# A change to a kernel

A Trainium2 kernel in Tile for eight cores. Each change is traced through the code before it is run; then its result is given, and at the end why.

## The inputs

From the reference program:

~~~python
D_MODEL = 2048
BATCH = 1
SEQ = 256
DEPTH = 1
CTX_LEN = 256
GRID_W = 64
EPS = 1e-6
N_MOD = 6
CONV_DIM = 2048
CONV_WIDTH = 31
DN_HEADS = 16
DN_DK = 128
DN_DV = 128
DN_QK = DN_HEADS * DN_DK
DN_V = DN_HEADS * DN_DV
SHORT_CONV = 5
CHUNK = 64
PEER_HEADS = 8
PEER_KEYS = 128
PEER_EXPERTS = PEER_KEYS * PEER_KEYS
PEER_QDIM = 256
PEER_HALF = PEER_QDIM // 2
PEER_TOPK = 16
PEER_BLOCK = 128
COL_GLU = 2 * CONV_DIM
COL_QKV = 2 * DN_QK + DN_V
COL_Z = DN_V
COL_AB = 4 * DN_HEADS
COL_BR = 2 * D_MODEL
IN_COLS = COL_GLU + COL_QKV + COL_Z + COL_AB + COL_BR
kernel_name = 'hybrid_conv_gdn_peer_prefix_dit'
_drawn_inputs = setup_float32
def setup_float32(seed: int = 0) -> dict:
    key = jax.random.key(0)
    ks = jax.random.split(key, 28)
    f32 = jnp.float32
    D = D_MODEL
    def nrm(k, shape, scale):
        return jax.random.normal(k, shape, f32) * scale
    dt = jnp.exp(jax.random.uniform(ks[14], (DEPTH, 2, DN_HEADS), f32,
                                    float(np.log(1e-3)), float(np.log(1e-1))))
    return {
        'x': nrm(ks[0], (BATCH, SEQ, D), 1.0),
        'c': nrm(ks[1], (BATCH, D), 1.0),
        'ctx': nrm(ks[2], (BATCH, CTX_LEN, D), 1.0),
        'c_ctx': nrm(ks[3], (D,), 1.0),
        'w_mod': nrm(ks[4], (DEPTH, D, N_MOD * D), 0.5 * D ** -0.5),
        'b_mod': nrm(ks[5], (DEPTH, N_MOD * D), 0.02),
        'norm1_g': 1.0 + nrm(ks[6], (DEPTH, D), 0.05),
        'norm2_g': 1.0 + nrm(ks[7], (DEPTH, D), 0.05),
        'w_in': nrm(ks[8], (DEPTH, D, IN_COLS), D ** -0.5),
        'conv_w': nrm(ks[9], (DEPTH, CONV_WIDTH, CONV_DIM), CONV_WIDTH ** -0.5),
        'conv_b': nrm(ks[10], (DEPTH, CONV_DIM), 0.02),
        'conv_ln_g': 1.0 + nrm(ks[11], (DEPTH, CONV_DIM), 0.05),
        'conv_ln_b': nrm(ks[12], (DEPTH, CONV_DIM), 0.02),
        'w_conv_out': nrm(ks[13], (DEPTH, CONV_DIM, D), CONV_DIM ** -0.5),
        'dn_short_w': nrm(ks[15], (DEPTH, SHORT_CONV, COL_QKV), SHORT_CONV ** -0.5),
        'dn_a_log': jnp.log(jax.random.uniform(ks[16], (DEPTH, 2, DN_HEADS), f32, 1.0, 16.0)),
        'dn_dt_bias': dt + jnp.log(-jnp.expm1(-dt)),
        'dn_norm_g': 1.0 + nrm(ks[17], (DEPTH, DN_DV), 0.05),
        'w_dn_out': nrm(ks[18], (DEPTH, DN_V, D), DN_V ** -0.5),
        'w_out': nrm(ks[19], (DEPTH, D, D), D ** -0.5),
        'peer_w_q': nrm(ks[20], (DEPTH, D, PEER_HEADS * PEER_QDIM), D ** -0.5),
        'peer_key1': nrm(ks[21], (DEPTH, PEER_HEADS, PEER_KEYS, PEER_HALF), PEER_HALF ** -0.5),
        'peer_key2': nrm(ks[22], (DEPTH, PEER_HEADS, PEER_KEYS, PEER_HALF), PEER_HALF ** -0.5),
        'peer_u': nrm(ks[23], (DEPTH, PEER_EXPERTS, D), D ** -0.5),
        'peer_v': nrm(ks[24], (DEPTH, PEER_EXPERTS, D), PEER_HEADS ** -0.5),
        'final_g': 1.0 + nrm(ks[25], (D,), 0.05),
    }
def setup_float32(seed=0):
    import zlib
    import numpy as np
    out = dict(_drawn_inputs(seed))
    spreads = {}
    factors = {'ctx': 3.62,
     'c_ctx': 5.771,
     'b_mod': 3.448,
     'norm1_g': 4.549,
     'norm2_g': 15.256,
     'conv_b': 37.259,
     'conv_ln_g': 40.247,
     'conv_ln_b': 64.0,
     'dn_norm_g': 7.417}
    for name, (base, spread) in spreads.items():
        noise = np.random.default_rng([zlib.crc32(name.encode()), seed]).standard_normal(out[name].shape)
        drawn = base * np.exp(spread * noise) if base else spread * noise
        out[name] = jnp.asarray(drawn.astype(out[name].dtype))
    for name, factor in factors.items():
        out[name] = (out[name] * factor).astype(out[name].dtype)
    return out
def setup_inputs():
    return {k: jnp.asarray(v).astype(jnp.bfloat16) for k, v in setup_float32(0).items()}
~~~

## The kernel

This version passes the check below. Parts that the changes do not touch are left out, as marked.

~~~python
import numpy as np
import ml_dtypes
import concourse.bass as bass
from concourse import mybir
from concourse.kernels.custom_comms.mesh import (
    tile_mesh_allgather_device,
    tile_mesh_alltoall_device,
)
BF = mybir.dt.bfloat16
F32 = mybir.dt.float32
U16 = mybir.dt.uint16
U32 = mybir.dt.uint32
F32R = mybir.dt.float32r
AF = mybir.ActivationFunctionType
ALU = mybir.AluOpType
AX = mybir.AxisListType
GROUPS = [list(range(8))]
EPS = 1e-6
KB = 1024
def input_shard_spec():
    return {}
def _const_tables():
# ... lines 23 to 48 left out
def kernel(tc, ins, outs):
# ... lines 50 to 55 left out
    V, S, P, T, G = nc.vector, nc.scalar, nc.tensor, nc.tensor, nc.gpsimd
    SY = nc.sync
    with tc.sbuf_pool(name="R", bufs=1) as RP, tc.sbuf_pool(name="M", bufs=1) as MP, tc.psum_pool(name="PS", bufs=1) as PP:
        def R(shape, dt, off, name):
            return RP.tile(shape, dt, name=name, offset=off)
        def M(shape, dt, name, tag=None, bufs=1):
            return MP.tile(shape, dt, name=name, tag=tag or name, bufs=bufs)
        def ps(name, shape=(128, 512), dt=F32, tag="mm", bufs=3):
            return PP.tile(list(shape), dt, name=name, tag=tag, bufs=bufs)
        def psm(name, shape=(128, 512), dt=F32):
            return ps(name, shape, dt, "mm", 2)
        def psg(name, shape=(128, 512), dt=F32):
            return ps(name, shape, dt, "gd", 4)
        def pst(name, shape=(128, 1024), dt=BF):
            return ps(name, shape, dt, "tr", 2)
        def par(ap, j):
            return ap.rearrange("p (c q) -> p q c", q=2)[:, j, :]
        def after(a, b):
            tc.add_manual_dep(a.ins, b.ins.name, mybir.DependencyInfo(mybir.DependencyClass.Sync, mybir.DependencyReason.DATA),
                              reason="load order")
# ... lines 76 to 83 left out
        S.dma_start(out=cb[:], in_=cb_d[:, 0:424])
        vr1 = M([64, 128], BF, "vr1", tag="vrow", bufs=3)
        S.dma_start(out=vr1[0:16, :], in_=ins["c"][0, :].rearrange("(k p) -> k p", p=128))
        S.dma_start(out=vr1[16:32, :], in_=ins["c_ctx"][:].rearrange("(k p) -> k p", p=128))
        S.dma_start(out=vr1[32:48, :], in_=ins["norm1_g"][0, :].rearrange("(k p) -> k p", p=128))
        S.dma_start(out=vr1[48:64, :], in_=ins["norm2_g"][0, :].rearrange("(k p) -> k p", p=128))
        vr2 = M([96, 128], BF, "vr2", tag="vrow", bufs=3)
        S.dma_start(out=vr2[:], in_=ins["b_mod"][0, :].rearrange("(k p) -> k p", p=128))
# ... lines 92 to 96 left out
        identf, tri0, tri1, ntri0, ntri1, onesf, samef = [cf[:, 128 * i:128 * (i + 1)] for i in range(7)]
# ... lines 98 to 126 left out
        st = {}
# ... lines 128 to 133 left out
        V.memset(mhalf[:], -0.5)
        def rsq(out, in_, scale, eps):
            n = out.shape[-1]
            V.tensor_scalar(out, in_, scale, eps, ALU.mult, ALU.add)
            return G.tensor_tensor(out, out, mhalf[:, 0:n], ALU.pow)
# ... lines 139 to 158 left out
        def h_half(pt, k2, c, a):
            xt = xc if c else xl
            for kk in range(2):
                k = 2 * k2 + kk
                oc = pt[:, kk * 256 + a * 128:kk * 256 + a * 128 + 128]
                for w in range(2):
                    P.matmul(oc, xt[:, a, k * 128:(k + 1) * 128], dgh[:, 2 * c + a, w, :], start=(w == 0), stop=(w == 1))
        def h_mm(k2, c, pool):
            pt = pool("ph")
            for a in range(2):
                h_half(pt, k2, c, a)
            return pt
        PEO = tc.manual_schedule(engines={mybir.EngineType.PE})
# ... lines 172 to 177 left out
        t_ = V.tensor_copy(vec1[:], pv[:, 0:64])
        after(t_, st["sq0"])
        bm = M([128, 96], F32, "bm")
        t_ = V.tensor_copy(bm[:], pv2[:, 0:96])
# ... lines 182 to 229 left out
        def h_ev(k2, c, pt):
            for kk in range(2):
                k = 2 * k2 + kk
                if c:
                    S.activation(hT[c][:, k, :], pt[:, kk * 256:(kk + 1) * 256], AF.Identity,
                                 scale=gn1[:, c, k:k + 1], bias=sh1[:, c, k:k + 1])
                else:
                    V.tensor_scalar(hT[c][:, k, :], pt[:, kk * 256:(kk + 1) * 256], gn1[:, c, k:k + 1],
                                    sh1[:, c, k:k + 1], ALU.mult, ALU.add)
# ... lines 239 to 243 left out
        def proj(out, s, j, c):
            for k in range(16):
                P.matmul(out, wsec[s][:, k, j * 128:(j + 1) * 128], hT[c][:, k, :], start=(k == 0), stop=(k == 15))
        so = [80 * KB]
        def SC(shape, dt, name):
            n = int(np.prod(shape[1:])) * (2 if dt == BF else 4)
            t = R(shape, dt, so[0], name)
            so[0] += (n + 31) // 32 * 32
            assert so[0] <= 112 * KB, so[0]
            return t
# ... lines 254 to 263 left out
        def proj_sec(s):
            for j in range(2):
                pp = psm("pj")
                nseg = 1 if s == "q" else 2
                for c in range(nseg):
                    proj(pp[:, c * 256:(c + 1) * 256], s, j, c)
                ev = pp[:, 0:nseg * 256].rearrange("p (c t) -> p c t", c=nseg)
                if j == 0:
                    V.tensor_copy(pads[s, j][:, :, 2:258], ev)
                else:
                    S.copy(pads[s, j][:, :, 2:258], ev)
        sqt = {}
        def conv_sec(s):
            n = 256 if s == "q" else 512
            si = "qkv".index(s)
            for j in range(2):
# ... lines 280 to 285 left out
                S.activation(th[:, 0:n], pp[:, 0:n], AF.Tanh, scale=0.5)
                V.scalar_tensor_tensor(convT[s][:, j, :], th[:, 0:n], 1.0, pp[:, 0:n], ALU.add, ALU.mult)
                if s == "v":
                    continue
                sqt[s, j] = M([128, 512], BF, "sq", tag="th2", bufs=2)
                S.activation(sqt[s, j][:, 0:n], convT[s][:, j, :], AF.Square)
        def norm_sec(s):
            nt = 2 if s == "q" else 4
            pss = psg("pss", (128, 8))
            for j in range(2):
                for a in range(nt):
                    P.matmul(pss[:, j * nt + a:j * nt + a + 1], sqt[s, j][:, a * 128:(a + 1) * 128], onesb[:, 0:1], start=True, stop=True)
            if s == "k":
                st["rkk"] = rsq(rk[:, 0:8], pss[:, 0:8], 1.0, 4 * EPS)
            else:
                st["rkq"] = rsq(rk[:, 8:12], pss[:, 0:4], 128.0, 512 * EPS)
        cdg = {}
        def cdiag(j):
# ... lines 304 to 307 left out
            for tap in range(31):
                dst = t[0][:, tap, :] if j else t[tap // 16][:, tap % 16, :]
                cdg[j, tap] = dst
                if (j and tap % 4) or (not j and tap % 2):
                    t_ = G.tensor_scalar(dst, ident, cw[:, j, tap:tap + 1], None, ALU.mult)
                    if j:
                        after(t_, st["rkq"])
                else:
                    V.tensor_scalar(dst, ident, cw[:, j, tap:tap + 1], None, ALU.mult)
# ... lines 317 to 329 left out
        for j in range(2):
            P.transpose(pv3[:, 8 + 8 * j:13 + 8 * j], par(vr4[:], j), ident[0:5, 0:5])
        own = M([128, 7], F32, "own")
        V.tensor_copy(own[:], pv3[:, 0:7])
        own2 = M([128, 10], F32, "own2")
        V.tensor_copy(own2[:].rearrange("p (v j) -> p j v", j=2), pv3[:, 8:24].rearrange("p (j v) -> p j v", j=2)[:, :, 0:5])
        for si, s in ((1, "k"), (2, "v"), (0, "q")):
            for j in range(2):
                for tap in range(5):
                    i = si * 2 + j
                    if s == "q":
                        S.activation(sdg[:, i * 5 + tap, :], ident, AF.Copy, scale=sw[:, i, tap:tap + 1])
                    else:
                        V.tensor_scalar(sdg[:, i * 5 + tap, :], ident, sw[:, i, tap:tap + 1], None, ALU.mult)
# ... lines 344 to 356 left out
        avf = av[:].rearrange("p (a d) h -> p a (d h)", a=4)
        V.tensor_tensor(avf, avf, dtb[:].rearrange("p d h -> p (d h)").unsqueeze(1).broadcast_to([128, 4, 4]), ALU.add)
        avx = av[:].rearrange("p a h -> p (a h)")
        sp1 = M([128, 16], F32, "sp1")
        V.scalar_tensor_tensor(sp1[:], avx, -1.0, avx, ALU.mult, ALU.min)
        S.activation(sp1[:], sp1[:], AF.Exp)
        S.activation(alg[:], alg[:], AF.Exp)
        S.activation(bv[:], bv[:], AF.Tanh, scale=0.5)
        S.activation(sp1[:], sp1[:], AF.Ln, bias=1.0)
        V.scalar_tensor_tensor(sp1[:], avx, 0.0, sp1[:], ALU.max, ALU.add)
        gg = M([128, 4, 4], F32, "gg")
        V.scalar_tensor_tensor(gg[:], sp1[:].rearrange("p (a e) -> p a e", a=4), -1.0,
                               alg[:].rearrange("p d h -> p (d h)").unsqueeze(1).broadcast_to([128, 4, 4]), ALU.mult, ALU.mult)
        nbet = M([128, 4, 4], F32, "nbet")
        V.tensor_scalar(nbet[:].rearrange("p a e -> p (a e)"), bv[:].rearrange("p a h -> p (a h)"), -0.5, -0.5, ALU.mult, ALU.add)
        hbet = M([128, 4, 4], F32, "hbet")
        V.tensor_scalar(hbet[:], nbet[:], -0.5, None, ALU.mult)
        rk = M([128, 12], F32, "rk")
        cdiag(0)
        proj_sec("v")
        pgc = psg("pgc", (128, 4, 4, 2))
        for d in range(2):
            P.matmul(pgc[:, :, 2 * d:2 * d + 2, 0], trif[d], gg[:, :, 2 * d:2 * d + 2], start=True, stop=True)
        P.matmul(pgc[:, :, :, 1], onesf, gg[:], start=True, stop=True)
        gc = M([128, 4, 4], F32, "gc")
        gl = M([128, 4, 4], F32, "gl")
# ... lines 383 to 414 left out
        def colw(nm, off, name, tag=None):
            t = R([128, 16, 256], BF, off, name) if off is not None else M([128, 16, 256], BF, name, tag=tag or name)
            SY.dma_start(out=t[:], in_=ins[nm][0, :, :].rearrange("(k p) c -> p k c", p=128)[:, :, bass.ds(pid * 256, 256)])
            return t
# ... lines 419 to 421 left out
        def wm2_load(m):
            st["wm2", m] = R([128, 16, 256], BF, (64 + 8 * (m % 2)) * KB, f"wm2_{m}")
            SY.dma_start(out=st["wm2", m][:], in_=wmod[:, :, bass.ds(pid * 256 + (m + 2) * 2048, 256)])
        ustg_off = {3: 64, 4: 68, 5: 72, 6: 76, 7: 8, 8: 12, 9: 16, 10: 20, 14: 8, 15: 12}
        def u_load(i, gate=None):
            n = uorder.index(i)
            if n in ustg_off:
                ustg[i] = R([128, 2048], BF, ustg_off[n] * KB, f"ustg{i}")
            else:
                ustg[i] = M([128, 2048], BF, "ustg", tag="stg", bufs=3)
            t_ = SY.dma_start(out=ustg[i][:], in_=utab[bass.ds(pid * 2048 + i * 128, 128), :])
            if gate is not None:
                after(t_, gate)
        wm2_load(0)
        wm2_load(1)
# ... lines 437 to 443 left out
        gn2 = M([128, 2], F32, "gn2")
        up = M([128, 2, 4, 94], BF, "up")
        G.memset(up[:], 0.0)
        zs = M([128, 2, 256], F32, "zs", tag="wab")
        brt = M([128, 2, 2, 256], BF, "brt")
        uc = M([128, 2, 256], F32, "uc", tag="dgh")
        def f_mod(m):
            if m % 2 == 0:
                st["pm2"] = psm("pm2", (128, 4))
            pm2 = st["pm2"]
            for j in range(2):
                c = (m % 2) * 2 + j
                for k in range(16):
                    P.matmul(pm2[:, c:c + 1], par(st["wm2", m][:, k, :], j),
                             scv[:, k, 0:1], start=(k == 0), stop=(k == 15))
                    yield 30
            if m < 2:
                wm2_load(m + 2)
            if m % 2:
                h = (m // 2) * 4
                V.scalar_tensor_tensor(mo2[:, h:h + 4], pm2[:], 0.5, own2[:, 2 + h:6 + h], ALU.mult, ALU.add)
            if m == 3:
                V.tensor_scalar(gt1[:], mo2[:, 0:2], 0.25, None, ALU.mult)
                V.scalar_tensor_tensor(gn2[:], mo2[:, 4:6], 1.0, own2[:, 0:2], ALU.add, ALU.mult)
        def f_proj(s, mid=None):
            pp = psm("pj2", (128, 2, 256))
            for j in range(2):
                for k in range(16):
                    if j == 0 and k == 8 and mid is not None:
                        mid()
                    P.matmul(pp[:, j, :], wsec[s][:, k, j * 128:(j + 1) * 128], hT[0][:, k, :], start=(k == 0), stop=(k == 15))
                    yield 125
            st["pp"] = pp
        def f_u(i):
            uT[i] = R([128, 8, 128, 2], BF, 48 * KB + 4 * KB * ((i + 4) % 16), f"uT{i}")
            up_ = ustg[i][:].bitcast(F32R)
            for hf in range(2):
                pt = (psg if st.get("late") else pst)("ptu", (128, 4, 128), F32)
                for k in range(4):
                    P.transpose(pt[:, k, :].bitcast(F32R), up_[:, (hf * 4 + k) * 128:(hf * 4 + k + 1) * 128], identf.bitcast(F32R))
                    yield 100
                dst = uT[i][:, hf * 4:(hf + 1) * 4, :, :].rearrange("p c e q -> p (c e q)")
                src = pt[:].rearrange("p c e -> p (c e)").bitcast(BF)
                if hf == 0 or i % 3 == 2:
                    t_ = V.tensor_copy(dst, src)
                    if "gate" in st:
                        after(t_, st["gate"])
                else:
                    S.copy(dst, src)
        def f_conv(j):
            pc_ = psm("pcv", (128, 4, 64))
            for tap in range(31):
                P.matmul(pc_[:], cdg[j, tap], up[:, j, :, tap:tap + 64], start=(tap == 0), stop=(tap == 30))
                yield 125
            S.activation(uc[:, j, :], pc_[:].rearrange("p r w -> p (r w)"), AF.Identity, bias=own[:, j:j + 1])
        uorder = [4, 5, 6, 7, 8, 9, 10, 11, 12, 13, 14, 15, 0, 1, 2, 3]
        def ln_stats(lsg):
            ls = M([128, 4], F32, "ls")
            V.tensor_reduce(ls[:], lsg[:].rearrange("p r f -> p f r"), AX.X, ALU.add)
            V.tensor_scalar(ls[:], ls[:], 1.0 / 2048, None, ALU.mult)
            lv = M([128, 4], F32, "lv")
            V.tensor_tensor(lv[:, 0:2], ls[:, 0:2], ls[:, 0:2], ALU.mult)
            V.tensor_tensor(lv[:, 0:2], ls[:, 2:4], lv[:, 0:2], ALU.subtract)
            V.tensor_scalar(lv[:, 0:2], lv[:, 0:2], 0.0, None, ALU.max)
            rsq(lv[:, 0:2], lv[:, 0:2], 1.0, EPS)
            V.scalar_tensor_tensor(lv[:, 2:4], ls[:, 0:2], -1.0, lv[:, 0:2], ALU.mult, ALU.mult)
            dgl = M([128, 4, 128], F32, "dgl", tag="th", bufs=2)
            st["lvp"] = V.tensor_tensor(dgl[:], identf.unsqueeze(1).broadcast_to([128, 4, 128]), lv[:].unsqueeze(2).broadcast_to([128, 4, 128]), ALU.mult)
            return dgl
        def u_step(n):
            while uorder[n] not in ustg:
                yield 10 ** 9
            yield from f_u(uorder[n])
            if n < 3:
                u_load(uorder[n + 11])
            elif n in (7, 8):
                u_load(uorder[n + 7])
            if n in (3, 5, 7, 9):
                st["d5"] = d5 = M([128, 4, 128], BF, "d5", tag="un", bufs=3)
                mv = st["m5g"][:].rearrange("p r f -> p (r f)")[:, (n - 3) * 2:(n - 3) * 2 + 4]
                G.tensor_tensor(d5[:], ident.unsqueeze(1).broadcast_to([128, 4, 128]), mv.unsqueeze(2).broadcast_to([128, 4, 128]), ALU.mult)
            if n in (4, 6, 8, 10):
                p5 = psm("p5")
                for kk in range(4):
                    P.matmul(p5[:, kk * 128:(kk + 1) * 128], onesb, st["d5"][:, kk, :], start=True, stop=True)
                    yield 66
                S.copy(st["m5B"][:, (n - 4) * 256:(n - 2) * 256].rearrange("p (r c q) -> p r q c", r=2, q=2), p5[:].rearrange("p (r q c) -> p r q c", r=2, q=2))
        def filler():
            yield from f_mod(0)
            yield from f_mod(1)
            yield from f_proj("a")
            ga_ = M([128, 2, 256], F32, "aev", tag="th2", bufs=2)
            S.copy(ga_[:], st["pp"][:])
            wco = st["wco"] = colw("w_conv_out", 24 * KB, "wco")
            yield from f_proj("g")
            st["wdn"] = colw("w_dn_out", 32 * KB, "wdn")
            gth = M([128, 2, 256], F32, "gth", tag="th2", bufs=2)
            S.activation(gth[:], st["pp"][:], AF.Tanh, scale=0.5)
            for j in range(2):
                V.scalar_tensor_tensor(up[:, j, :, 15:79], gth[:, j, :].rearrange("p (r w) -> p r w", r=4), 1.0,
                                       ga_[:, j, :].rearrange("p (r w) -> p r w", r=4), ALU.add, ALU.mult)
            yield from f_mod(2)
            yield from f_mod(3)
            mo5 = M([128, 2], F32, "mo5")
            V.tensor_copy(mo5[:], mo2[:, 6:8])
            m5g = st["m5g"] = M([128, 8, 2], F32, "m5g")
            tile_mesh_allgather_device(tc, m5g[:], mo5[:], "R p f -> S p R f", replica_groups=GROUPS)
            for n in range(3, 7):
                u_load(uorder[n])
            yield from f_conv(0)
            yield from f_conv(1)
            for n in (0, 1, 2, 9, 10):
                u_load(uorder[n])
            usq = M([128, 2, 256], F32, "usq", tag="th2", bufs=2)
            S.activation(usq[:], uc[:], AF.Square)
            pxo = psm("pxo", (128, 2, 2, 128), BF)
            for j in range(2):
                for a in range(2):
                    P.transpose(pxo[:, j, a, :], par(xo[:, a, :], j), ident)
                    yield 66
            xT = st["xT"] = M([128, 2, 256], BF, "xT", tag="up")
            S.copy(xT[:].rearrange("p j t -> p (j t)"), pxo[:].rearrange("p j a t -> p (j a t)"))
            pls = psm("pls", (128, 4))
            for w, src in ((0, uc), (1, usq)):
                for a in range(2):
                    for j in range(2):
                        P.matmul(pls[:, 2 * w + a:2 * w + a + 1], src[:, j, a * 128:(a + 1) * 128], onesf[:, 0:1], start=(j == 0), stop=(j == 1))
                        yield 120
            lst = M([128, 4], F32, "lst")
            V.tensor_copy(lst[:], pls[:])
            lsg = M([128, 8, 4], F32, "lsg")
            tile_mesh_allgather_device(tc, lsg[:], lst[:], "R p f -> S p R f", replica_groups=GROUPS)
            yield from f_proj("z", lambda: st.__setitem__("lv", ln_stats(lsg)))
            lv = st["lv"]
            zth = M([128, 2, 256], F32, "zth", tag="th2", bufs=2)
            S.activation(zth[:], st["pp"][:], AF.Tanh, scale=0.5)
            t_ = V.scalar_tensor_tensor(zs[:], zth[:], 1.0, st["pp"][:], ALU.add, ALU.mult)
            after(t_, st["lvp"])
            pbc = psm("pbc", (128, 4, 128))
            for i in range(4):
                P.matmul(pbc[:, i, :], onesf, lv[:, i, :], start=True, stop=True)
                yield 263
            hg = M([128, 4], F32, "hg")
            V.tensor_scalar(hg[:], own[:, 2:6], 0.5, None, ALU.mult)
            us = M([128, 2, 256], BF, "us", tag="ags", bufs=2)
            rB = pbc[:, 0:2, :].rearrange("p a t -> p (a t)")
            mB = pbc[:, 2:4, :].rearrange("p a t -> p (a t)")
            for j in range(2):
                un = M([128, 256], F32, "un", tag="un", bufs=3)
                V.tensor_tensor(un[:], uc[:, j, :], rB, ALU.mult)
                V.tensor_tensor(un[:], un[:], mB, ALU.add)
                uth = M([128, 256], F32, "uth", tag="un", bufs=3)
                S.activation(uth[:], un[:], AF.Tanh, scale=hg[:, j:j + 1], bias=hg[:, 2 + j:3 + j])
                V.tensor_scalar(un[:], un[:], own[:, 2 + j:3 + j], own[:, 4 + j:5 + j], ALU.mult, ALU.add)
                V.scalar_tensor_tensor(us[:, j, :], uth[:], 1.0, un[:], ALU.add, ALU.mult)
            usG = M([128, 8, 512], BF, "usG", tag="Cc")
            tile_mesh_allgather_device(tc, usG[:], us[:].rearrange("p j t -> p (j t)"), "R p f -> S p R f", replica_groups=GROUPS)
            st["usG"] = True
            yield from f_proj("b1")
            S.activation(brt[:, 0, :, :], st["pp"][:], AF.Tanh, scale=0.5)
            while not st.get("late"):
                yield 10 ** 9
            yield from u_step(0)
            yield from f_proj("b2")
            S.activation(brt[:, 1, :, :], st["pp"][:], AF.Tanh, scale=0.5)
            st["m5B"] = M([128, 2048], BF, "m5B")
            yield from u_step(1)
            yield from u_step(2)
            pyc = psm("pyc", (128, 2, 256))
            for j in range(2):
                for k in range(16):
                    P.matmul(pyc[:, j, :], wco[:, k, j * 128:(j + 1) * 128], usG[:, k // 2, (k % 2) * 256:(k % 2) * 256 + 256],
                             start=(k == 0), stop=(k == 15))
                    yield 125
            m1 = st["m1"] = M([128, 2, 256], F32, "m1", tag="th2", bufs=2)
            V.scalar_tensor_tensor(m1[:], brt[:, 0, :, :], 1.0, pyc[:], ALU.add, ALU.mult)
            for n in range(3, 16):
                yield from u_step(n)
        fgen = filler()
        def fill(ns):
            while ns > 0:
                try:
                    ns -= next(fgen)
                except StopIteration:
                    return
        def fill_until(key):
            while key not in st:
                next(fgen)
        def tok(s, dst, nt):
            pt = pst("ptk", (128, 2, nt, 128))
            for j in range(2):
                for a in range(nt):
                    P.transpose(pt[:, j, a, :], convT[s][:, j, a * 128:(a + 1) * 128], ident)
            if s == "v":
                S.copy(dst[:], pt[:])
                return
            c0 = 0 if s == "k" else 8
            V.tensor_tensor(dst[:].rearrange("p j a t -> p (j a) t"), pt[:].rearrange("p j a t -> p (j a) t"),
                            rk[:, c0:c0 + 2 * nt].unsqueeze(2).broadcast_to([128, 2 * nt, 128]), ALU.mult)
        def feat(src, dst, nt):
            pt = pst("ptk2", (128, 2, nt, 128))
            for j in range(2):
                for a in range(nt):
                    P.transpose(pt[:, j, a, :], src[:, j, a, :], ident)
            V.tensor_copy(dst[:], pt[:])
        conv_sec("v")
        tok("k", kn, 4)
        conv_sec("q")
        feat(kn, knT, 4)
        fill(700)
        go = [0]
        def GT(shape, dt, name):
            n = int(np.prod(shape[1:])) * (2 if dt == BF else 4)
            t = R(shape, dt, go[0], name)
            go[0] += n
            assert go[0] <= 16 * KB
            return t
        gs = [80 * KB]
        def GS(n, name):
            t = R([128, n], BF, gs[0], name)
            gs[0] += 2 * n
            assert gs[0] <= gs_end
            return t
        gring = {}
        def GR(n, name, bufs):
            base, cnt = gring.get(name, (None, 0))
            if base is None:
                base = gs[0]
                gs[0] += 2 * n * bufs
                assert gs[0] <= gs_end
            gring[name] = (base, cnt + 1)
            return R([128, n], BF, base + (cnt % bufs) * 2 * n, f"{name}_{cnt}")
# ... lines 676 to 689 left out
        def qgscale():
            for h in range(2):
                for a in range(2):
                    for d in range(2):
                        V.tensor_scalar(qg[:, h, a, d, :], qn[:, h, a, :], eg[:, a, 2 * d + h:2 * d + h + 1], None, ALU.mult)
        def p8(t, seg):
            return t[:, 4 * seg:4 * seg + 4, :]
        for seg in (1, 0):
            pg = psg("pgram", (128, 2, 2, 128))
            for h in range(2):
                for a in range(2):
                    kt_ = knT[:, h, 2 * seg + a, :]
                    P.matmul(pg[:, h, a, :], kt_, kt_, start=True, stop=True)
            ees = {}
            for d in range(2):
                pr = psg("pr", (128, 4, 128))
                P.matmul(pr[:], ident, negm[d].unsqueeze(1).broadcast_to([128, 4, 128]), start=True, stop=False)
                for h in range(2):
                    for a in range(2):
# ... lines 709 to 719 left out
            if seg == 1:
                norm_sec("q")
                cdiag(1)
                fill(1000)
                tok("v", vn, 4)
                fill(500)
                tok("q", qn, 2)
                fill(500)
                feat(qn, qnT, 2)
                qgscale()
            else:
                fill(1500)
                pq = psg("pqk", (128, 2, 2, 128))
                for h in range(2):
                    for a in range(2):
                        P.matmul(pq[:, h, a, :], qnT[:, h, a, :], knT[:, h, a, :], start=True, stop=True)
                S.copy(qk[:], pq[:])
                for d in range(2):
# ... lines 738 to 745 left out
        def attn():
            pa = pst("pat", (128, 2, 4, 128))
            for d in range(2):
                for p in range(4):
                    P.transpose(pa[:, d, p, :], ees[d][:, p, :], ident)
            S.copy(at[:], pa[:])
        def qgs():
            pa = pst("pqg", (128, 8, 128))
            for i in range(8):
                h, a, d = i // 4, i // 2 % 2, i % 2
                P.transpose(pa[:, i, :], qg[:, h, a, d, :], ident)
            S.copy(qgT[:].rearrange("p h a d t -> p (h a d) t"), pa[:])
        mkv = mk[:].rearrange("p (l w c) -> p l w c", l=7, w=2)
        for lvl in range(7):
            sz = 1 << lvl
            def half(ap, w):
                return ap.rearrange("p q (n two s) -> p q n two s", two=2, s=sz)[:, :, :, w, :]
            def half1(ap, w):
                return ap.rearrange("p (n two s) -> p n two s", two=2, s=sz)[:, :, w, :]
            def comp(ap):
                return ap.rearrange("p q (n s) -> p q n s", s=sz)
            def mask(w):
                m = half1(mkv[:, lvl, w, :], w)
                return m.unsqueeze(1).broadcast_to([128, 8, 64 // sz, sz])
            if lvl == 0:
                for d in range(2):
# ... lines 772 to 775 left out
                    V.copy_predicated(half(DM[d][:], d), mask(d), half(MM[d][:], d))
                fill(1500)
                continue
            for d in range(2):
                py = psg("py", (128, 8, 64))
                for p in range(8):
                    P.matmul(py[:, p, :], MM[d][:, p, :], half1(DT[d][:, p, :], 1 - d), start=True, stop=True)
                S.copy(half(yys[d], 1 - d), comp(py[:]))
                if d == 0:
                    fill(300)
            if lvl == 2:
                attn()
            elif lvl == 3:
                qgs()
            else:
                fill(500)
            for d in range(2):
                pzt = psg("pzt", (128, 8, 64))
                for p in range(8):
                    P.matmul(pzt[:, p, :], DM[d][:, p, :], half1(yys[d][:, p, :], 1 - d), start=True, stop=True)
                if lvl < 6:
                    pz = psg("pz", (128, 8, 64))
                    for p in range(8):
                        P.matmul(pz[:, p, :], yys[d][:, p, :], half1(DM[d][:, p, :], d), start=True, stop=True)
                if lvl == 6:
                    r0, c0 = 64 * d, 64 - 64 * d
                    S.copy(DT[d][r0:r0 + 64, 0:4, c0:c0 + 64], pzt[r0:r0 + 64, 0:4, :])
                    V.tensor_copy(DT[d][r0:r0 + 64, 4:8, c0:c0 + 64], pzt[r0:r0 + 64, 4:8, :])
                    continue
                if lvl == 5:
                    for n in range(2):
                        r0, c0 = 64 * n + 32 * d, 64 * n + 32 - 32 * d
                        (V.tensor_copy if n else S.copy)(DT[d][r0:r0 + 32, :, c0:c0 + 32], pzt[r0:r0 + 32, :, 32 * n:32 * n + 32])
                    for n in range(2):
                        r0, c0 = 64 * n + 32 - 32 * d, 64 * n + 32 * d
                        (V.tensor_copy if n else S.copy)(DM[d][r0:r0 + 32, :, c0:c0 + 32], pz[r0:r0 + 32, :, 32 * n:32 * n + 32])
                    continue
                V.copy_predicated(half(DT[d][:], 1 - d), mask(1 - d), comp(pzt[:]))
                if lvl < 6:
                    V.copy_predicated(half(DM[d][:], d), mask(d), comp(pz[:]))
            fill(500)
        Sst = {}
        RF = 380
        vnew = {}
        chains = [(h, d) for d in range(2) for h in range(2)]
        for step in range(4):
            pk, pvn, psn, vds = {}, {}, {}, {}
            if step:
                for d in range(2):
                    pk[d] = psg("pks", (128, 2, 128))
                    for h in range(2):
                        P.matmul(pk[d][:, h, :], knT[:, h, order[d][step], :], Sst[h, d, step - 1][:], start=True, stop=True)
                    fill(RF)
            for d in range(2):
                tl = order[d][step]
                pvn[d] = psg("pvn", (128, 2, 128))
                for h in range(2):
                    e = 2 * d + h
                    if step:
                        X = GR(128, "xx", 4)
                        V.scalar_tensor_tensor(X[:], pk[d][:, h, :], neg[:, tl, e:e + 1], vb[:, e, tl, :], ALU.mult, ALU.add)
                        X = X[:]
                    else:
                        X = vb[:, e, tl, :]
                    P.matmul(pvn[d][:, h, :], DT[d][:, 4 * (tl // 2) + 2 * h + tl % 2, :], X, start=True, stop=True)
                fill(RF)
            for d in range(2):
                tl = order[d][step]
                if step < 3:
                    psn[d] = psg("psn", (128, 2, 128))
                    for h in range(2):
                        e = 2 * d + h
                        vd = GR(128, "vd", 4)
                        S.activation(vd[:], pvn[d][:, h, :], AF.Copy, scale=ekd[:, tl, e:e + 1])
                        P.matmul(psn[d][:, h, :], kn[:, h, tl, :], vd[:], start=True, stop=True)
                    fill(RF)
                if step >= 2:
                    vw = GS(256, f"vw{step}{d}")
# ... lines 854 to 856 left out
            if step < 3:
                for d in range(2):
                    tl = order[d][step]
                    for h in range(2):
                        e = 2 * d + h
                        Sn = GS(128, f"S{h}{d}{step}")
                        if step:
                            V.scalar_tensor_tensor(Sn[:], Sst[h, d, step - 1][:], egl[:, tl, e:e + 1], psn[d][:, h, :], ALU.mult, ALU.add)
                        else:
                            V.tensor_copy(Sn[:], psn[d][:, h, :])
                        Sst[h, d, step] = Sn
        po = psg("po", (128, 4, 128))
        for h in range(2):
            for a in range(2):
                st0 = 2 + a
                st1 = 3 - a
                o_ = po[:, 2 * h + a, :]
                P.matmul(o_, qgT[:, h, a, 0, :], Sst[h, 0, st0 - 1][:], start=True, stop=False)
                P.matmul(o_, qgT[:, h, a, 1, :], Sst[h, 1, st1 - 1][:], start=False, stop=False)
                P.matmul(o_, at[:, 0, 2 * h + a, :], vnew[h, 0, a], start=False, stop=False)
                P.matmul(o_, at[:, 1, 2 * h + a, :], vnew[h, 1, a], start=False, stop=True)
        sso = M([128, 4], F32, "sso")
        osq = M([128, 128], BF, "osq")
        for i in range(4):
            S.activation(osq[:], po[:, i, :], AF.Square, accum_out=sso[:, i:i + 1])
        ro = M([128, 4], F32, "ro")
        t_ = V.tensor_scalar(ro[:], sso[:], 1.0 / 128, EPS, ALU.mult, ALU.add)
        if "lvp" in st:
            after(t_, st["lvp"])
        G.tensor_tensor(ro[:], ro[:], mhalf[:, 0:4], ALU.pow)
        on = M([128, 4, 128], BF, "on", tag="ee", bufs=2)
        for i in range(4):
            V.tensor_scalar(on[:, i, :], po[:, i, :], ro[:, i:i + 1], None, ALU.mult)
        fill(2500)
        pot = psg("pot", (128, 4, 128), BF)
        for i in range(4):
            P.transpose(pot[:, i, :], on[:, i, :], ident)
        og = M([128, 2, 256], BF, "og", tag="ags", bufs=2)
        V.scalar_tensor_tensor(og[:].rearrange("p h t -> p (h t)"), pot[:].rearrange("p h t -> p (h t)"), own[:, 6:7],
                               zs[:].rearrange("p h t -> p (h t)"), ALU.mult, ALU.mult)
        oG = R([128, 8, 512], BF, 0, "oG")
        tile_mesh_allgather_device(tc, oG[:], og[:].rearrange("p j t -> p (j t)"), "R p f -> S p R f", replica_groups=GROUPS)
        st["late"] = True
        fill_until("usG")
        fill(3000)
        wdn, wo = st["wdn"], st["wo"]
        pyd = psm("pyd", (128, 2, 256))
        for j in range(2):
            for k in range(16):
                mm = P.matmul(pyd[:, j, :], wdn[:, k, j * 128:(j + 1) * 128], oG[:, k // 2, (k % 2) * 256:(k % 2) * 256 + 256],
                         start=(k == 0), stop=(k == 15))
                if j + k == 0:
                    for n in (7, 8):
                        u_load(uorder[n], mm)
        fill_until("m1")
        m1, xT = st["m1"], st["xT"]
        m2 = M([128, 2, 256], F32, "m2", tag="th2", bufs=2)
        mg = M([128, 2, 256], BF, "mg", tag="ags", bufs=2)
        for j in range(2):
            V.scalar_tensor_tensor(m2[:, j, :], brt[:, 1, j, :], 1.0, pyd[:, j, :], ALU.add, ALU.mult)
            V.tensor_tensor(mg[:, j, :], m1[:, j, :], m2[:, j, :], ALU.add)
        mG = M([128, 8, 512], BF, "mG", tag="Cc")
        tile_mesh_allgather_device(tc, mG[:], mg[:].rearrange("p j t -> p (j t)"), "R p f -> S p R f", replica_groups=GROUPS)
        fill(5500)
        pyo = psm("pyo", (128, 2, 256))
        for j in range(2):
            for k in range(16):
                mm = P.matmul(pyo[:, j, :], par(wo[:, k, :], j), mG[:, k // 2, (k % 2) * 256:(k % 2) * 256 + 256],
                         start=(k == 0), stop=(k == 15))
        xn = M([128, 2, 256], F32, "xn")
        xsq = M([128, 2, 256], F32, "xsq", tag="th2", bufs=2)
        for j in range(2):
            V.scalar_tensor_tensor(xn[:, j, :], pyo[:, j, :], gt1[:, j:j + 1], xT[:, j, :], ALU.mult, ALU.add)
            V.tensor_tensor(xsq[:, j, :], xn[:, j, :], xn[:, j, :], ALU.mult)
        fill(900)
        pxs = psm("pxs", (128, 2))
        for a in range(2):
            for j in range(2):
                P.matmul(pxs[:, a:a + 1], xsq[:, j, a * 128:(a + 1) * 128], onesf[:, 0:1], start=(j == 0), stop=(j == 1))
        xst = M([128, 2], F32, "xst")
        V.tensor_copy(xst[:], pxs[:])
        xsg = M([128, 8, 2], F32, "xsg")
        tile_mesh_allgather_device(tc, xsg[:], xst[:], "R p f -> S p R f", replica_groups=GROUPS)
        xss = M([128, 2], F32, "xss")
        fill(1700)
        V.tensor_reduce(xss[:], xsg[:].rearrange("p r f -> p f r"), AX.X, ALU.add)
        st["gate"] = V.tensor_scalar(xss[:], xss[:], 1.0 / 2048, EPS, ALU.mult, ALU.add)
        G.tensor_tensor(xss[:], xss[:], mhalf[:, 0:2], ALU.pow)
        fill(2600)
        prb = psm("prb", (128, 2, 128))
        for i in range(2):
            dgf = M([128, 128], F32, "dgf", tag="dgf", bufs=2)
            V.tensor_scalar(dgf[:], identf, xss[:, i:i + 1], None, ALU.mult)
            P.matmul(prb[:, i, :], onesf, dgf[:], start=True, stop=True)
        h2o = M([128, 2, 256], BF, "h2o", tag="ags", bufs=2)
        for j in range(2):
# ... lines 953 to 955 left out
        h2 = M([128, 8, 512], BF, "h2", tag="A1")
        tile_mesh_allgather_device(tc, h2[:], h2o[:].rearrange("p j t -> p (j t)"), "R p f -> S p R f", replica_groups=GROUPS)
        fill(10 ** 8)
        pwm = pst("pwm", (128, 512), F32)
        for n in range(8):
            P.matmul(pwm[:], ident, wo[:, 2 * n:2 * n + 2, :], start=True, stop=True)
        def h2k(k):
            return h2[:, k // 2, (k % 2) * 256:(k % 2) * 256 + 256]
# ... lines 964 to 972 left out
        for a in range(2):
            tile_mesh_alltoall_device(tc, xr[:, a, :], xtk[:, a, :], "R (S a) f -> S (R a) f", replica_groups=GROUPS)
        vv = [None] * 16
        vld = [None] * 16
        vtab = ins["peer_v"][0, :, :]
        def load_v(i):
            vv[i] = R([128, 2048], BF, 4 * KB * i, f"v{i}")
            vld[i] = SY.dma_start(out=vv[i][:], in_=vtab[bass.ds(pid * 2048 + i * 128, 128), :])
            after(vld[i], vld[i - 3] if i >= 3 else vgate)
        pk12 = psm("pk12", (128, 2, 128), BF)
        for i in range(2):
            P.transpose(pk12[:, i, :], k12[:, i, :], ident)
        kf = M([128, 2, 128], F32, "kf", tag="brt")
        V.tensor_copy(kf[:], pk12[:])
        pq_ = psm("pq_", (128, 2, 256))
        for j in range(2):
            for k in range(16):
# ... lines 990 to 995 left out
        qf = M([128, 2, 2, 128], F32, "qf", tag="th", bufs=2)
        psc = psm("psc", (128, 2, 2, 128))
        for a in range(2):
            asl = slice(a * 128, (a + 1) * 128)
            V.tensor_copy(qf[:, 0, a, :], pq_[:, 0, asl])
            vgate = S.copy(qf[:, 1, a, :], pq_[:, 1, asl])
            for i in range(2):
                P.matmul(psc[:, a, i, :], qf[:, i, a, :], kf[:, i, :], start=True, stop=True)
        for i in range(12):
            load_v(i)
# ... lines 1006 to 1011 left out
        for a in range(2):
# ... lines 1013 to 1020 left out
            V.tensor_tensor(cand[:, a, :].rearrange("p (x y) -> p x y", x=16), tv[:, a, 0, :].unsqueeze(2).broadcast_to([128, 16, 16]),
                            tv[:, a, 1, :].unsqueeze(1).broadcast_to([128, 16, 16]), ALU.add)
            V.max(best[:, a, 0:8], cand[:, a, :])
            V.max_index(bpos[:, a, 0:8], best[:, a, 0:8], cand[:, a, :])
# ... lines 1025 to 1036 left out
        for i in range(2):
            for a in range(2):
# ... lines 1039 to 1041 left out
                V.tensor_tensor(eq[:], eq[:], tif[:, a, i, :].unsqueeze(1).broadcast_to([128, 16, 16]), ALU.mult)
                V.tensor_reduce(pkd[:, i, a, :], eq[:], AX.X, ALU.add)
        V.tensor_copy(pk[:, 0:2, :, :], pkd[:])
        nb0 = M([128, 2], F32, "nb0")
# ... lines 1046 to 1053 left out
        gl_ = M([128, 16, 256], BF, "gel", tag="Cc")
        def act_tiles(i2, mid=()):
            pac = psg("pac", (128, 2, 256))
            for ii in range(2):
                for k in range(16):
                    P.matmul(pac[:, ii, :], uT[2 * i2 + ii][:, k // 2, :, k % 2], h2k(k), start=(k == 0), stop=(k == 15))
                if ii == 0:
                    for s in mid:
                        s()
            S.activation(gl_[:, 2 * i2:2 * i2 + 2, :], pac[:], AF.Gelu_apprx_tanh)
# ... lines 1064 to 1069 left out
        pkG = M([128, 8, 96], BF, "pkG", tag="swr")
        tile_mesh_allgather_device(tc, pkG[:], pk[:].rearrange("p a b c -> p (a b c)"), "R p f -> S p R f", replica_groups=GROUPS)
        ppk = psm("ppk", (128, 3, 2, 128), BF)
        pkC = M([128, 6, 8, 16], BF, "pkC", tag="up")
        V.tensor_copy(pkC[:].rearrange("p q r k -> p r q k"), pkG[:].rearrange("p r (q k) -> p r q k", q=6))
# ... lines 1075 to 1094 left out
        def scatter(q):
            Ah, Bh = hot[q // 4]
            pw = pst("pw", (128, 4, 128), F32)
            for t in range(4):
                P.matmul(pw[:, t, :], Bh[:, :, q % 4 * 4 + t], Ah[:, :, q % 4 * 4 + t], start=True, stop=True)
            dst = wsnd[:].rearrange("p d (i t) -> p t (d i) ", t=32)[:, q * 4:q * 4 + 4, :]
            if q % 2:
                S.copy(dst, pw[:])
            else:
                V.tensor_copy(dst, pw[:])
# ... lines 1105 to 1127 left out
        def y_part(a, fc, parts=1):
            w = 512 // parts
            for q in range(parts):
                c0 = fc * 512 + q * w
                py_ = psm("pyx")
                for i in range(16):
                    P.matmul(py_[:, 0:w], gl_[:, i, a * 128:(a + 1) * 128], vv[i][:, c0:c0 + w], start=(i == 0), stop=(i == 15))
                V.tensor_tensor(yp[:, a, c0:c0 + w], py_[:, 0:w], m5B[:, c0:c0 + w], ALU.mult)
        def y_send(a, lo, hi):
            cs = slice(lo * 512, hi * 512)
            tile_mesh_alltoall_device(tc, rc[:, a, cs], yp[:, a, cs], "R (S a) f -> S (R a) f", replica_groups=GROUPS)
        def y_sum(a, lo, hi):
            if lo == 0:
                pfs[a] = psg("pf", (128, 256))
                P.matmul(pfs[a][:], ident, xr[:, a, :], start=True, stop=False)
            pf = pfs[a]
            for fc in range(2 * lo, 2 * hi):
                P.matmul(pf[:], sel[:, fc, :], rc[:, a, fc * 256:(fc + 1) * 256], start=False, stop=(fc == 7))
            if hi == 4:
                x2q = R([128, 256], BF, (96 + a) * KB, f"x2q{a}")
                fss = M([128, 1], F32, f"fss{a}")
                S.activation(x2q[:], pf[:], AF.Square, accum_out=fss[:])
                pfs[a] = (pf, fss)
        def y_out(a):
            pf, fss = pfs[a]
            pn = psg("pn", (128, 1))
            P.matmul(pn[:], samef, fss[:], start=True, stop=True)
            rf = M([128, 1], F32, f"rf{a}")
            rsq(rf[:], pn[:], 1.0 / 2048, EPS)
            ob = R([128, 256], BF, (98 + a) * KB, f"ob{a}")
            V.scalar_tensor_tensor(ob[:], pf[:], rf[:], fgB[:], ALU.mult, ALU.mult)
            obG = R([128, 8, 256], BF, (100 + 4 * a) * KB, f"obG{a}")
            tile_mesh_allgather_device(tc, obG[:], ob[:], "R p f -> S p R f", replica_groups=GROUPS)
            for fc in range(8):
                (SY if fc % 2 else S).dma_start(out=ov[a, fc], in_=obG[fc * 16:fc * 16 + 16, :, :])
# ... lines 1163 to 1180 left out
~~~

## The check

Each version is built for the chip and then run in the instruction-level simulator with its race detector on. The run must end, and the outputs must be finite and agree with the reference within bounds. A version can fail by a data race, a semaphore race, a deadlock, NaN or inf, wrong values, a read of memory that it has not written, or a refusal by the build. The simulator fills memory that was never written with NaN and refuses most reads of bytes that still belong to an earlier tile. Tile gives a tile its slot at its first write; tiles of one tag take their slots in the order in which the code first writes them, while other ready work may be reordered; a deadlock over slots is found when the kernel is built.

## Change 1, to the kernel above

~~~diff
--- before.py
+++ after.py
@@ -466,7 +466,7 @@
                 V.tensor_scalar(gt1[:], mo2[:, 0:2], 0.25, None, ALU.mult)
                 V.scalar_tensor_tensor(gn2[:], mo2[:, 4:6], 1.0, own2[:, 0:2], ALU.add, ALU.mult)
         def f_proj(s, mid=None):
-            pp = psm("pj2", (128, 2, 256))
+            pp = (psg if st.get("late") else psm)("pj2", (128, 2, 256))
             for j in range(2):
                 for k in range(16):
                     if j == 0 and k == 8 and mid is not None:
@@ -603,13 +603,10 @@
             S.activation(brt[:, 0, :, :], st["pp"][:], AF.Tanh, scale=0.5)
             while not st.get("late"):
                 yield 10 ** 9
-            yield from u_step(0)
             yield from f_proj("b2")
             S.activation(brt[:, 1, :, :], st["pp"][:], AF.Tanh, scale=0.5)
             st["m5B"] = M([128, 2048], BF, "m5B")
-            yield from u_step(1)
-            yield from u_step(2)
-            pyc = psm("pyc", (128, 2, 256))
+            pyc = psg("pyc", (128, 2, 256))
             for j in range(2):
                 for k in range(16):
                     P.matmul(pyc[:, j, :], wco[:, k, j * 128:(j + 1) * 128], usG[:, k // 2, (k % 2) * 256:(k % 2) * 256 + 256],
@@ -617,7 +614,7 @@
                     yield 125
             m1 = st["m1"] = M([128, 2, 256], F32, "m1", tag="th2", bufs=2)
             V.scalar_tensor_tensor(m1[:], brt[:, 0, :, :], 1.0, pyc[:], ALU.add, ALU.mult)
-            for n in range(3, 16):
+            for n in range(16):
                 yield from u_step(n)
         fgen = filler()
         def fill(ns):
@@ -815,7 +812,7 @@
                     V.copy_predicated(half(DM[d][:], d), mask(d), comp(pz[:]))
             fill(500)
         Sst = {}
-        RF = 380
+        RF = 250
         vnew = {}
         chains = [(h, d) for d in range(2) for h in range(2)]
         for step in range(4):
@@ -900,7 +897,7 @@
         fill_until("usG")
         fill(3000)
         wdn, wo = st["wdn"], st["wo"]
-        pyd = psm("pyd", (128, 2, 256))
+        pyd = psg("pyd", (128, 2, 256))
         for j in range(2):
             for k in range(16):
                 mm = P.matmul(pyd[:, j, :], wdn[:, k, j * 128:(j + 1) * 128], oG[:, k // 2, (k % 2) * 256:(k % 2) * 256 + 256],
~~~

### Trace

1. The diff, hunk by hunk.
- `f_proj`: `pp` takes a "gd" PSUM slot (4 banks) instead of "mm" (2 banks) once `st["late"]` is set.
- Filler after "b1": `u_step(0)`, `u_step(1)` and `u_step(2)` leave their places, and `pyc` moves from "mm" to "gd".
- Filler tail: `range(3, 16)` becomes `range(16)`.
- `RF` drops from 380 to 250. It is the argument of every `fill(RF)` in the recurrence.
- `pyd` moves from "mm" to "gd".

2. PSUM slots. "mm" 2, "gd" 4 and "tr" 2 make 8 one-bank slots. `(128, 2, 256)` F32 is 2048 bytes, one bank, so shape and space hold. Can the "gd" ring lock up? Late users in order are `pot`, possibly `pj2` for b1, `pj2` for b2, `pyd`, `pyc`, then the `ptu` tiles. `pot` is freed by `og`, and each `pj2` by its Tanh on ScalarE. `pyd` lives until `m2`, and `pyc` until `m1`. Both are complete before any `ptu` is needed in the new order. At most `pyd`, `pyc` and one or two short tiles are live, so no cycle shows.

3. Moved `u_step`s. `ustg` entries n = 0, 1, 2 are loaded after the convolutions under tag "stg", bufs 3. `u_step(0)` to `u_step(2)` then load n = 11, 12, 13 into the same ring, each after its own `f_u` has read the old tile. Entries 7 and 8 are loaded at the first `pyd` matmul, before `fill_until("m1")`. Offsets 8 and 12 KB lie above `oG` (0 to 8 KB). `uT` for n = 12 to 15 lands on 64 to 76 KB, where entries 3 to 6 were already consumed. These places close.

4. `RF`. The filler is a Python generator, so `fill(ns)` decides which instructions have been traced by a given program point. Which main-line reads need a filler write traced earlier? The one to test is `zs`. It is created by `zs = M([128, 2, 256], F32, "zs", tag="wab")`, and its only printed write is in the filler after `f_proj("z", ...)`: `V.scalar_tensor_tensor(zs[:], zth[:], 1.0, st["pp"][:], ...)`. The main line reads it as `zs[:].rearrange("p h t -> p (h t)")` when making `og`, before `st["late"]` and before `fill_until("usG")`. Nothing like `fill_until` guards that read, so only the budget does.

5. Yields needed before the `zs` write: `f_mod(0)`, `f_mod(1)` 64 at 30; "a", "g" 64 at 125; `f_mod(2)`, `f_mod(3)` 64 at 30; convolutions 62 at 125; `pxo` 4 at 66; `pls` 8 at 120; "z" 32 at 125; then one further resume. That is 24,814 ns.

6. Printed fills by hand, up to the recurrence.
- 700: 24 yields of `f_mod`. 1000: 34 more, 58 of 64.
- 500: the last 6, then 3 of "a". 500: 7. 1500: 19. Level 0's 1500: 31.
- Level 1 (300, 500, 500): 3 + 4 + 4, giving 42. Levels 2 and 3 (300, 500 each): 56.
- Level 4: 3 + 4 gives 63; the last 500 takes 1 more, then 13 of `f_mod(2)`.
- Level 5: 10 + 17 + 17 gives 57 of 64.
- Level 6: 7 end `f_mod(3)`, then 1 of `f_conv(0)`, then 4 + 4. The convolutions stand at 9 of 62.

7. Count of `fill(RF)`: `pk` 2 per step for steps 1 to 3 (6), `pvn` 2 per step for four steps (8), `psn` 2 per step for steps 0 to 2 (6). Total 20.

8. Old value, as a check on the method. With 125 ns yields, 380 takes 4 yields (375 leaves 5). Thirteen fills bring the convolutions to 61; the fourteenth takes 1 and the 4 of `pxo`; two take the 8 of `pls`; four take 16 of "z". `fill(2500)` takes the other 16, resumes past them and emits `zs`, with 500 left for `pbc`. So the old `zs` write is traced before `og`, and "lvp" is in `st` at `ro`. The count agrees with a passing kernel.

9. New value. 250 takes exactly 2 yields of 125, so the loss per fill is 250 ns, not 130. Twenty fills give 40 yields: convolutions at 49 of 62. `fill(2500)` takes the last 13 (875 left), the 4 of `pxo` (611 left), and 6 of `pls`. The generator stops before the "z" projection has issued a matmul. `if "lvp" in st` is false and quietly skips its ordering edge.

10. `og` therefore multiplies `pot` by a `zs` that has had no write. Does a later line supply it? `fill_until("usG")` emits the `zs` write, but after the `og` read in program order. Dependencies are taken from traced accesses, so that write is a later write and cannot feed the earlier read. Tag "wab" and a slot given at first write mean the read finds no bytes of its own: unwritten memory, or an earlier "wab" tile.

11. Left-out lines. The gaps in the segment loop, level 0 and elsewhere could hold further fills. About 4,250 ns more would be needed to reach the `zs` write. The printed calls alone account for the old version.

12. Other reads at that point. `own`, `mhalf` and `po` are main-line. `wdn`, `wo` and `usG` are read after `fill_until("usG")`, and `m1` and `xT` after `fill_until("m1")`. Only `zs` is exposed.

13. Weighing. The PSUM moves and reordered `u_step`s close. The shorter `RF` leaves the `zs` write traced after its reader, which holds on every schedule. The forecast is a read of `zs` before anything wrote it. The build refusing such a read, or finding no slot for it, is the lesser alternative, and hidden fills are the way it could still pass.

Verdict before the run: it reads memory that it has not written, or goes out of bounds (chance of passing: 14 in 100).

### Result

The version read memory that it had not written, or went out of bounds.

~~~text
concourse.bass_interp.WorkerFailure: Worker process crashed during simulation: 4 (exit code 1), 5 (exit code 1), 6 (exit code 1), 7 (exit code 1), 8 (exit code 1)
Worker 4 raised RuntimeError: Attempt to read data for sbuf tensor zs_934 (id: 102) accessed memory that's potentially conflicting with
- wab_135 (line 62, id: 19)
(The other workers' errors are in this exception's `raised`, and on stderr.)
~~~

## Trying a fix

Steps 9 and 10 of the trace found this fault. The message's `zs_934` is the `zs` that `og` reads, and `wab_135` is the earlier tile of tag "wab" whose bytes it still meets, since the filler's write of `zs` is traced only after that read. Worker 4 is quoted.

~~~diff
--- before.py
+++ after.py
@@ -580,4 +580,5 @@
             t_ = V.scalar_tensor_tensor(zs[:], zth[:], 1.0, st["pp"][:], ALU.add, ALU.mult)
             after(t_, st["lvp"])
+            st["zs"] = True
             pbc = psm("pbc", (128, 4, 128))
             for i in range(4):
@@ -886,4 +887,5 @@
             V.tensor_scalar(on[:, i, :], po[:, i, :], ro[:, i:i + 1], None, ALU.mult)
         fill(2500)
+        fill_until("zs")
         pot = psg("pot", (128, 4, 128), BF)
         for i in range(4):
~~~

The key is set after the write of `zs`, and `fill_until("zs")` runs before `og`, so the write precedes the read whatever `RF` is. It stops at the first `pbc` matmul, before `us`, so the "ags" order stays `og`, `us`. The z projection still uses "mm" because "late" is unset. The skipped edge at `ro` carries no data. The remaining risk is the change's "gd" moves: `pyd`, `pyc` and one `ptu` fit in four slots, so passing is likely. Chance of passing: 80 in 100.

The patched version was refused by the build.

~~~text
[INTERNAL_ERROR] [NCC_INLA001] Unhandled exception with message: === BIR verification failed ===
Reason: Instruction output is consumed by FP32r matmult I-2297 but is not rounded to FP32r
Instruction: I-2027
Opcode: DMACopy
Instruction Source: (DMACopy: I-2027)Source Kernel "test_kernel:timed_kernel"File "kernel.py",line 432
~~~

### A second try, on top of the first

The first try's cause stands, because step 9's missing yields are a matter of counting, but this run shows no simulator result, so only the refusal can be read. The message puts I-2027, a DMACopy, at line 432, which counts to the `SY.dma_start` in `u_load`. It writes `ustg` as bf16. The only printed FP32r matmults are the transposes in `f_u`, so I-2297 is likely one of them: it reads those bytes through `bitcast(F32R)`, and the build wants an FP32r operand rounded by its writer. The unchanged kernel passes with these lines, so what in the moved `u_step` calls exposed the rule is not shown. A repair can take the unrounded bytes out of an FP32r operand. Transposing the same words as F32, already the dtype of `pt` and `identf`, does that at the one consumer.

~~~diff
--- before.py
+++ after.py
@@ -477,9 +477,9 @@
         def f_u(i):
             uT[i] = R([128, 8, 128, 2], BF, 48 * KB + 4 * KB * ((i + 4) % 16), f"uT{i}")
-            up_ = ustg[i][:].bitcast(F32R)
+            up_ = ustg[i][:].bitcast(F32)
             for hf in range(2):
                 pt = (psg if st.get("late") else pst)("ptu", (128, 4, 128), F32)
                 for k in range(4):
-                    P.transpose(pt[:, k, :].bitcast(F32R), up_[:, (hf * 4 + k) * 128:(hf * 4 + k + 1) * 128], identf.bitcast(F32R))
+                    P.transpose(pt[:, k, :], up_[:, (hf * 4 + k) * 128:(hf * 4 + k + 1) * 128], identf)
                     yield 100
                 dst = uT[i][:, hf * 4:(hf + 1) * 4, :, :].rearrange("p c e q -> p (c e q)")
~~~

With F32 on all three operands, no printed matmult is FP32r, so the quoted rule has no printed consumer left. Shapes and bytes stay the same, and a transpose moves each 32-bit pair of bf16 values whole. The risks are a left-out FP32r reader, an F32 transpose that alters some bit patterns, and a race or slot fault in the change's new order that no run has yet reached. These leave passing somewhat more likely than not. Chance of passing: 66 in 100.

The patched version passed the check.

The run confirms that the two patches together pass; the patched version was not run on a chip. `fill_until("zs")` cures the read. The F32 transposes give up the FP32r ones, and no run tested them alone. That `identf` is F32 rests on a left-out line. "what in the moved `u_step` calls exposed the rule" assumes too much: change 1 alone got as far as the simulator, so no run ties the refusal to those calls. The edge at `ro` is still skipped.

## Why change 1 failed

The deciding rule is in the stated check: a tile gets its slot at its first write, so a read traced earlier has no bytes of its own. Before the change no key guarded `zs`; only the `fill` budgets, with `RF = 380`, put its write ahead of `og`.

A second rule showed once the read was cured: the build can refuse an FP32r matmult whose operand was not rounded to FP32r by its writer. `ustg` comes from a plain DMA as bf16 and `f_u` read it through `bitcast(F32R)`. With those transposes in F32 the build accepts the kernel. The kernel before the change had the same lines and passed, and the runs do not show what made the difference.

By the code a chip would be harmed (not run) by change 1: `og` would multiply by leftover bytes, since the real write is traced later.

The trace in hindsight. Steps 4 to 10 decided it: the unguarded `zs` read, then the yield count. Recounting gives the same 24,814 ns, 20 calls, and 49 of 62.

Step 2 is false in "Both are complete before any `ptu` is needed in the new order". `fill_until("m1")` returns only at the next yield, after `u_step(0)` has issued its first `ptu` transpose, and `m2`, which reads `pyd`, comes later. Its order "`pj2` for b2, `pyd`" is also false: after `fill_until("usG")` and `fill(3000)` only 25 of b1's 32 matmuls are traced, so `pyd` precedes b2. Its list of late users also leaves out "z": with change 1 alone that `f_proj` starts after `st["late"]` is set, so its `pj2` is a "gd" tile too, and its last reader is the `zs` write, not its Tanh. In the patched version "z" is traced before `st["late"]` and stays in "mm". The verdict used none of these.

Step 6 counted only the printed fills, and step 11 left hidden ones open; the result shows that any such fills fell short of the `zs` write, and of step 10's two outcomes it shows the earlier "wab" tile.

The trace did not look at the FP32r operands of `f_u`. Nothing in the diff touches their dtypes, and the refusal appeared only once the first patch was in.

To carry over. When a change alters the budgets that pace a generator of instructions, or what the generator yields ahead of a write, recount where the generator stands at each main-line read of a tile it writes, and see whether a key or only the budget guards that read.
